# A change to a kernel

A Trainium2 kernel in raw Bass. Each change is traced through the code before it is run; then its result is given, and at the end why.

## The inputs

From the reference program:

~~~python
D_MODEL = 1024
BATCH = 1
SEQ = 512
DEPTH = 1
HEAD_DIM = 64
FOX_HEADS = 8
SB_HEADS = 4
POOL_GROUPS = 4
POOL_WINDOWS = (2, 4, 8, 16)
POOL_GROUP_DIM = 64
FOX_W = FOX_HEADS * HEAD_DIM
SB_W = SB_HEADS * HEAD_DIM
POOL_W = POOL_GROUPS * POOL_GROUP_DIM
D_MIX = FOX_W + POOL_W + SB_W
Q_BLOCK = 128
EPS = 1e-6
NEG = -1e30
IN_SPLITS = (
    FOX_W, FOX_W, FOX_W, FOX_W,
    FOX_HEADS,
    POOL_W, POOL_W,
    SB_W, SB_W, SB_W, SB_W,
)
D_IN = sum(IN_SPLITS)
DEPTH_2 = 2
N_A_LAYERS = DEPTH_2 // 2
N_B_LAYERS = DEPTH_2 - N_A_LAYERS
M_HEADS = 4
M_DV = D_MODEL // M_HEADS
M_DK = M_DV // 2
M_CHUNK = 64
GATE_CAP = 15.0
M_QK_W = M_HEADS * M_DK
M_V_W = M_HEADS * M_DV
M_IN_COLS = 2 * M_QK_W + 2 * M_V_W + 2 * M_HEADS
M_SPLITS = [M_QK_W, 2 * M_QK_W, 2 * M_QK_W + M_V_W, 2 * M_QK_W + 2 * M_V_W, 2 * M_QK_W + 2 * M_V_W + M_HEADS]
A_HEAD_DIM = 64
A_Q_HEADS = D_MODEL // A_HEAD_DIM
A_KV_HEADS = 4
A_GROUP = A_Q_HEADS // A_KV_HEADS
WINDOW = 128
PLE_DIM = 256
def setup_inputs(seed=0):
    out = dict(first_inputs(seed))
    for name, value in second_inputs(seed + 1).items():
        if name != "x":
            out[name + "_2"] = value
    return out
def setup_inputs(seed=0):
    import zlib
    import numpy as np
    out = dict(_drawn_inputs(seed))
    spreads = {}
    factors = {'norm_g': 4.388,
     'q_norm_g': 31.036,
     'k_norm_g': 26.308,
     'pool_scale': 22.882,
     'a_b_igate_2': 200.0,
     'a_head_norm_g_2': 200.0,
     'kv_b_2': 8.0,
     'b_b_q_2': 47.857,
     'b_sinks_2': 8.0,
     'b_b_o_2': 4.247,
     'ple_b_gate_2': 8.0,
     'a_b_fgate_2': 8.0}
    for name, (base, spread) in spreads.items():
        noise = np.random.default_rng([zlib.crc32(name.encode()), seed]).standard_normal(out[name].shape)
        drawn = base * np.exp(spread * noise) if base else spread * noise
        out[name] = __import__('jax').numpy.asarray(drawn.astype(out[name].dtype))
    for name, factor in factors.items():
        out[name] = (out[name] * factor).astype(out[name].dtype)
    return out
~~~

## The kernel

This version passes the check below. Parts that the changes do not touch are left out, as marked.

~~~python
from contextlib import ExitStack
import numpy as np
import concourse.bass as bass
from concourse import mybir
F32 = mybir.dt.float32
F32R = mybir.dt.float32r
I32 = mybir.dt.int32
BF16 = mybir.dt.bfloat16
ACT = mybir.ActivationFunctionType
ALU = mybir.AluOpType
P = 128
T = 512
NT = T // P
D = 1024
KD = D // P
D_FF = 4 * D
HALF_FF = D_FF // 2 // P
HD = 64
FOX_HEADS, SB_HEADS, POOL_GROUPS = 8, 4, 4
M_HEADS, M_DK, M_DV = 4, 128, 256
Q_HEADS = 16
POOL_WINDOWS = (2, 4, 8, 16)
PAD = POOL_WINDOWS[-1]
ROPE_DIM, ROPE_THETA = 16, 500000.0
ALPHA = float((2 * 2) ** 0.25)
EPS, LN_EPS, CAP = 1e-6, 1e-5, 15.0
QK_SCALE = HD ** -0.5
NEG = -1e30
RAW_SLOTS, W_SLOTS = 2, 4
X_PARTS = 4
WOVEN = 3
ACC = 4
PACKED_AT = {0: 0, 1: T, 3: T + 3 * P, 2: 2 * T}
# ... lines 34 to 41 stand in the diff
PHASES += [("rope3", 10, 1, "act"), ("v3", 2, 1, "act"), ("out3", 8, 1, "dve")]
PHASES += [(n.format(1), t, b, e) for n, t, b, e in _MLP]
class Phase:
    def __init__(self, first, tiles, per_tile, act_before, dve_before, reader):
        self.first, self.tiles, self.per_tile, self.reader = first, tiles, per_tile, reader
        self.blocks = int(tiles * per_tile)
        self.last = first + self.blocks
        self.act_before, self.dve_before = act_before, dve_before
        self.before = act_before if reader == "act" else dve_before
# ... lines 51 to 53 left out
    for name, tiles, per_tile, reader in PHASES:
        ph = out[name] = Phase(block, tiles, per_tile, act, dve, reader)
        ph.bank_read = dict(held)
# ... lines 57 to 62 left out
PLAN, N_BLOCKS = plan()
# ... lines 64 to 66 left out
    half = ROPE_DIM // 2
# ... lines 68 to 80 left out
    count = np.minimum(np.arange(PAD)[None, None, :] + 1.0, window[:, :, None])
# ... lines 82 to 94 left out
    at, cols = {}, []
    for name, a in parts.items():
        a = np.asarray(a, np.float32)
        at[name] = (sum(x.shape[1] for x in cols), a.shape[1])
# ... lines 99 to 127 left out
def build(nc, x, weights, constants, params, positions, ple_in, out):
    with ExitStack() as ctx:
        def sb(name, shape, dt=F32, where=None):
            if where is None:
                return ctx.enter_context(nc.sbuf_tensor(name, shape, dt, side="right"))
            return where.enter_context(nc.sbuf_tensor(name, shape, dt, side="left"))
        def sem(name):
            return ctx.enter_context(nc.semaphore(name))
        X = sb("X", [P, KD, T])
        A_hi = sb("A_hi", [P, KD, T], F32R, ctx)
        A_lo = sb("A_lo", [P, KD, T], F32R, ctx)
        W_raw = sb("W_raw", [P, RAW_SLOTS, KD * P])
        W_hi = sb("W_hi", [P, W_SLOTS, KD * P], F32R, ctx)
        W_lo = sb("W_lo", [P, W_SLOTS, KD * P], F32R, ctx)
        CONST = sb("CONST", [P, CONSTANTS.shape[1]])
        PARAM = sb("PARAM", [P, N_PARAMS])
        SUM, SQSUM = sb("SUM", [P, T]), sb("SQSUM", [P, T])
        SQ = sb("SQ", [P, 2, T])
        MEAN = sb("MEAN", [P, T])
        COS, SIN = sb("COS", [P, T]), sb("SIN", [P, T])
        MIX = sb("MIX", [P, 2, T])
        SMALL = sb("SMALL", [P, 64])
        NEG_SINK = sb("NEG_SINK", [P, Q_HEADS])
        GK = sb("GK", [P, 1])
        EPS_COL = sb("EPS_COL", [P, 2])
        HOLD, HOLD_ACT = sb("HOLD", [1, 1 + W_SLOTS]), sb("HOLD_ACT", [1, 20])
        IDENT_B, FOX_MASK_B = sb("IDENT_B", [P, P], BF16), sb("FOX_MASK_B", [P, P], BF16)
        BEFORE_B, PAST_B = sb("BEFORE_B", [P, P], BF16), sb("PAST_B", [P, P], BF16)
# ... lines 156 to 162 stand in the diff
                R_hi, R_lo = sb("R_hi", [P, KD, T], F32R, sub), sb("R_lo", [P, KD, T], F32R, sub)
                RSTD = sb("RSTD", [P, T], F32, sub)
                POS_I = sb("POS_I", [1, T], I32, sub)
                POS_F = sb("POS_F", [1, T], F32, sub)
            G1 = sb("G1", [P, 8, T], F32, part)
            with ExitStack() as sub:
                NEG_C = sb("NEG_C", [P, FOX_HEADS, T], BF16, sub)
                with ExitStack() as prelude:
                    FF = sb("FF", [FOX_HEADS, 3, T], F32, prelude)
                    FF_PART = sb("FF_PART", [FOX_HEADS, 3, T], BF16, prelude)
                    WIN = sb("WIN", [P, 2, PAD + T], F32, prelude)
                    POOLED = sb("POOLED", [P, 2, T], F32, prelude)
                PR, PT = sb("PR", [P, 2, T], F32, sub), sb("PT", [P, 2, T], F32, sub)
                O_T = sb("O_T", [P, NT, P], F32, sub)
            with ExitStack() as sub:
                ATT = sb("ATT", [P, 2, PACKED], F32, sub)
# ... lines 179 to 182 left out
        with ExitStack() as part:
            MQK = sb("MQK", [P, 8, T], F32, part)
# ... lines 185 to 209 left out
        PS = ctx.enter_context(nc.psum_tensor("PS", [P, 8, T], F32))
        def const(name, width=None, row=slice(None), skip=0):
            at, full = CONST_AT[name]
            return CONST[row, at + skip:at + skip + (width or full)]
        def param(name, i=0, rows=slice(None)):
            at = PARAM_AT[name][0]
            return PARAM[rows, at + i:at + i + 1]
# ... lines 217 to 220 left out
        w_hi, w_lo = sem("w_hi"), sem("w_lo")
        raw_hi, raw_lo = sem("raw_hi"), sem("raw_lo")
        block_done = sem("block_done")
        sums_read = {"act": sem("sums_read_act"), "dve": sem("sums_read_dve")}
        by_act, by_dve = sums_read["act"], sums_read["dve"]
# ... lines 226 to 235 left out
        turned = sem("turned")
        v_ready = sem("v_ready")
# ... lines 238 to 240 left out
        mix_ready = sem("mix_ready")
        gated = sem("gated")
        embedded = sem("embedded")
        proj_part = sem("proj_part")
        pos_float, pos_wide = sem("pos_float"), sem("pos_wide")
# ... lines 246 to 252 stand in the diff
            sem("m_" + n) for n in ("tanh", "capped", "soft", "log_f", "shifted", "rows", "cols_turned", "cols"))
        m_spread, m_dec, m_scored, m_w, m_weighed, m_den_read, m_var, m_sd, m_normed, m_turned = (
            sem("m_" + n) for n in ("spread", "dec", "scored", "w", "weighed", "den_read", "var", "sd", "normed", "turned"))
        late_gates = sem("late_gates")
# ... lines 257 to 280 left out
                return h * self.width(v) if self.paired else 0
        def fox_keys(i):
# ... lines 283 to 288 stand in the diff
        def sum_columns(p):
            return SMALL[:, 16 + 8 * (p % 2):24 + 8 * (p % 2)]
# ... lines 291 to 295 left out
        def packed_scores(h, j=None, skip=0):
            banks = PS[:, 3:6, :] if h % 2 == 0 else PS[:, 0:3, :]
            flat = banks.rearrange("p b t -> p (b t)")
            return flat[:, 0:PACKED] if j is None else flat[:, PACKED_AT[j] + skip:PACKED_AT[j] + T - j * P]
        def packed(buffer, slot, j=None, skip=0, width=None):
            if j is None:
                return buffer[:, slot, :]
            at = PACKED_AT[j] + skip
            return buffer[:, slot, at:at + (width or T - j * P - skip)]
# ... lines 305 to 308 left out
        TURNED_BANK = [0, 1, 2, 4, 5, 3, 6, 7]
        def mixed1(k):
            return QK[:, k, :] if not isinstance(k, int) or k < 4 else G1[:, k, :]
# ... lines 312 to 319 left out
            def wait(self):
                n = self.n
                if self.loop is not None:
                    n = self.start + (self.n - self.start) + self.loop * self.per
                self.eng.wait_ge(self.s, n)
# ... lines 325 to 352 left out
            def split(n, s, use):
                r = s % RAW_SLOTS
                pool.wait_ge(w_in[r], 16 * (use + 1))
                if not early(n, W_SLOTS):
                    pool.wait_ge(block_done, n - W_SLOTS + 1)
                pool.tensor_tensor(HOLD[:, 1 + s:2 + s], HOLD[:, 0:1], HOLD[:, 0:1], ALU.add)
                pool.tensor_scalar(W_hi[:, s, :], W_raw[:, r, :], 1.0, 1.0, ALU.mult, ALU.mult).then_inc(w_hi, 1)
                pool.wait_ge(w_hi, n + 1)
                pool.tensor_tensor(W_lo[:, s, :], W_raw[:, r, :], W_hi[:, s, :].bitcast(F32),
                                   ALU.subtract).then_inc(w_lo, 1)
# ... lines 363 to 373 left out
        def _(pe):
            def product(phase, hi, lo, ready, ready_at, beside=None, woven=False,
# ... lines 376 to 401 left out
                def tile(i, j):
# ... lines 403 to 413 left out
                    for b in range(per):
                        slot = (ph.first + j * per + b) % W_SLOTS
                        pe.wait_ge(w_lo, i * per + (ph.first + b + 1))
                        for k in range(KD):
# ... lines 418 to 424 left out
                            done = pe.matmul(PS[:, bank, :], W_hi[:, slot, w], lo[:, kk, :], start=False, stop=last)
# ... lines 426 to 428 left out
                grouped(pe, ph.tiles, tile, ACC)
                if beside:
# ... lines 431 to 444 stand in the diff
            def angles():
                pe.wait_ge(pos_float, 1)
                pe.wait_ge(mix_ready, KD)
                pe.matmul(PS[:, 6, :], const("one", row=slice(0, 1)), POS_F[:], start=True, stop=True).then_inc(pos_wide, 1)
            def norm_columns(source, bank):
                for t in range(NT):
                    mm = pe.matmul(PS[:, bank, t:t + 1], source[:, t * P:t * P + P], const("mean", 1), start=True,
# ... lines 452 to 505 left out
            def head_norm(i):
                if i == 0:
                    pe.wait_ge(c_rest, 16)
                pe.wait_ge(qk_sq, i + 1)
                if i >= 2:
# ... lines 511 to 522 stand in the diff
                    first, width = S.keys(i)
                    if v >= 2:
                        pe.wait_ge(S.exped, 2 * (v - 1))
                    for h in range(2):
                        half = slice(h * HD, h * HD + HD)
                        pe.matmul(PS[:, score_bank(v, h), 0:width], queries(p)[half, i * P:i * P + P],
                                  keys_of(p)[half, first:first + width], start=True, stop=False)
                    mw = min(mask.shape[1], width)
                    for h in range(2):
                        bank = score_bank(v, h)
                        if log_gates is not None:
                            pe.matmul(PS[:, bank, 0:width], ONE_B[:], log_gates(p, h)[:, 0:width], start=False, stop=False)
                        mm = pe.matmul(PS[:, bank, width - mw:width], IDENT_B[:], mask[:, mask.shape[1] - mw:], start=False,
                                       stop=True)
                    mm.then_inc(S.scored, 1)
# ... lines 538 to 540 left out
                def transposes(v, n, heads):
# ... lines 542 to 544 left out
                    for h in heads:
                        for j in range(S.width(v) // P):
                            at = S.at(v, h) + j * P
                            mm = pe.transpose(PS[:, 6 + n % 2, at:at + P], PR_[:, n % 2, at:at + P], const("ident"))
                    mm.then_inc(S.turned, 1)
                def weigh(v, n, heads):
                    p, i = v // NT, v % NT
                    keys_from, width = S.keys(i)
# ... lines 553 to 558 stand in the diff
                            at = S.at(v, h) + j * P
                            mm = pe.matmul(PS[:, p % 2, i * P + h * HD:i * P + h * HD + HD], PT_[:, n % 2, at:at + P],
                                           values(p, keys_from // P + j)[:, half], start=j == 0, stop=(j + 1) * P == width)
                    mm.then_inc(S.weighed, 1)
# ... lines 563 to 568 stand in the diff
                        if before:
                            weigh(*before)
                        before = v, n, heads
                    if v + 2 < S.steps:
# ... lines 573 to 601 stand in the diff
                            pe.matmul(packed_scores(h, j, (i - j) * P), const("minus_one"), packed(SP_T, h % 2, i), start=False,
# ... lines 603 to 645 stand in the diff
                for t in range(NT):
                    for r in range(2):
                        mm = pe.transpose(PS[:, 6, (t * 2 + r) * M_HEADS:(t * 2 + r + 1) * M_HEADS],
# ... lines 649 to 664 left out
                def scores(h):
                    if h:
                        pe.wait_ge(m_w, h)
                    for j in range(NT):
                        mm = pe.matmul(packed_scores(1, j), MQK[:, 2 * h + 1, j * P:j * P + P], MQK[:, 2 * h, j * P:T],
                                       start=j != 3, stop=True, skip_group_check=True)
                    mm.then_inc(m_scored, 1)
# ... lines 672 to 711 left out
            def from_a(phase, stage, beside=None, woven=False, between=None):
                product(phase, A_hi, A_lo, a_lo, KD * A_STAGE[stage], beside=beside, woven=woven,
                        between=between)
# ... lines 715 to 739 left out
            def rope_swap(i):
# ... lines 741 to 744 left out
                pe.matmul(PS[:, beside_bank(i), :], const("rope"), RAWQ[:, i % 2, :], start=True,
# ... lines 746 to 761 stand in the diff
            from_a("v2", "x1", turn_values("v2", 6))
# ... lines 763 to 787 left out
        def _(act):
            own = Own(act, act_own)
            held, tables = [0], [8]
            def sums(phase, step):
                ph = PLAN[phase]
                def tile(i, j):
                    act.wait_ge(block_done, (i + 1) * int(ph.per_tile) + ph.first)
                    step(i, PS[:, j % ACC, :], ph.before + i)
                grouped(act, ph.tiles, tile, ACC)
            def split(source, k, stage, ready, at):
                act.wait_ge(ready, at)
                act.activation(A_hi[:, k, :], source, ACT.Copy).then_inc(a_hi, 1)
# ... lines 800 to 816 left out
            def first_norm():
# ... lines 818 to 829 left out
                act.activation(SMALL[:, 48:52], PS[:, 5, 0:NT], ACT.Sqrt, bias=EPS_COL[:, 0:1]).then_inc(sd_ready, 1)
                for k in range(KD):
                    split(MIX[:, k % 2, :], k, 0, mix_ready, k + 1)
# ... lines 833 to 839 stand in the diff
                if i >= 2:
                    act.wait_ge(qk_normed, i - 1)
                act.activation(MIX[:, i % 2, :], PS[:, 4 + i % 2, :], ACT.Sqrt, bias=EPS_COL[:, 0:1]).then_inc(qk_sd, 1)
            def head_squares(i):
                act.wait_ge(by_dve, i + 1)
                if i >= 2:
# ... lines 846 to 856 stand in the diff
                        if n < 8:
# ... lines 858 to 865 stand in the diff
                    act.activation(PX[:, i - 4, PAD:], bank, ACT.Copy).then_inc(by_act, 1)
            def values(at_v, bias=False):
                def step(i, bank, at):
                    if i >= 2:
                        act.wait_ge(turned, at_v + i - 1)
                    if bias:
# ... lines 872 to 878 stand in the diff
                def step(i, bank, at):
# ... lines 880 to 886 stand in the diff
                    act.activation(A_hi[:, p, :], MIX[:, 0, :], ACT.Copy).then_inc(a_hi, 1)
                def exponent(v, n, h):
# ... lines 889 to 892 left out
                    act.activation(PR_[:, n % 2, at:at + width], PS[:, score_bank(v, h), 0:width], ACT.Exp,
                                   bias=SMALL[:, 2 * i + h:2 * i + h + 1],
# ... lines 895 to 901 left out
                before = None
                for v in range(S.steps):
                    p, i = v // NT, v % NT
# ... lines 905 to 910 stand in the diff
                        before = v, n, heads
                    if mixed_at is not None:
# ... lines 913 to 923 left out
            def stick_breaking():
                def softplus(h):
                    z = packed(ATT, h % 2)
                    own(act.activation(z, z, ACT.Exp, scale=-1.0))
                    own.wait()
                    act.activation(z, z, ACT.Ln, bias=1.0).then_inc(sb_soft, 1)
                def magnitude(h):
                    act.wait_ge(sb_scored, h + 1)
                    if h >= 2:
                        act.wait_ge(sb_weighed, h - 1)
                    own(act.activation(packed(ATT, h % 2), packed_scores(h), ACT.Abs))
                    own.wait()
# ... lines 936 to 964 stand in the diff
                act.wait_ge(by_act, PLAN["qk2"].act_before + 1)
                act.activation(MG[:, 1, :], MG[:, 0, :], ACT.Tanh, scale=1.0 / CAP).then_inc(m_tanh, 1)
                act.wait_ge(m_capped, 1)
                fg = slice(32, 32 + M_HEADS)
# ... lines 969 to 1053 left out
            def rope(i, bank, at):
                if i >= 2:
                    act.wait_ge(roped, i - 1)
                act.activation(RAWQ[:, i % 2, :], bank, ACT.Identity, bias=param("b_rope", i)).then_inc(by_act, 1)
# ... lines 1058 to 1064 stand in the diff
                act.wait_ge(fox_rows, 3)
# ... lines 1066 to 1076 stand in the diff
            for k in range(KD):
                split(X[:, k, :], k, 2, by_dve, PLAN["out1"].before + k + 1)
            qk_into = into(lambda i: MQK[:, 2 * i if i < M_HEADS else 2 * (i - M_HEADS) + 1, :], ACT.Copy)
# ... lines 1080 to 1107 left out
        def _(dve):
            own = Own(dve, dve_own)
            def low_part(k, stage_at, source):
                dve.wait_ge(a_hi, k + (stage_at + 1))
                dve.tensor_tensor(A_lo[:, k, :], source, A_hi[:, k, :].bitcast(F32), ALU.subtract).then_inc(a_lo, 1)
# ... lines 1113 to 1119 stand in the diff
                dve.wait_ge(zeroed, 1)
            def angles():
# ... lines 1122 to 1204 left out
            def fox_qk():
                for i in range(8):
                    dve.wait_ge(qk_sd, i + 1)
                    own(dve.reciprocal(MIX[:, i % 2, :], MIX[:, i % 2, :]))
                    own.wait()
# ... lines 1210 to 1220 stand in the diff
                    bank = score_bank(v, 0)
                    dve.wait_ge(S.scored, v + 1)
# ... lines 1223 to 1241 left out
                def outputs(p):
# ... lines 1243 to 1250 left out
                    dve.tensor_tensor(O_[:].rearrange("p t (h c) -> p (t h) c", h=2),
                                      PS[:, p % 2, :].rearrange("p (n c) -> p n c", c=HD),
                                      total.unsqueeze(2).broadcast_to([P, 2 * NT, HD]), ALU.mult).then_inc(S.o_read, 1)
                def mix(p):
                    if not gate:
# ... lines 1256 to 1264 stand in the diff
                    maxima(v)
                    if i == NT - 1 and not gate:
# ... lines 1267 to 1269 left out
                    before = next(((v, n, heads) for n, heads in S.groups(v) if n % 2), None)
# ... lines 1271 to 1274 left out
                    if i == 0 and p >= 2 and not gate:
                        low_part(p - 2, a_at, MIX[:, 0, :])
                if before:
                    copy(*before)
# ... lines 1279 to 1290 stand in the diff
                for s in range(steps):
                    rows = slice(HD, P) if s == steps - 1 else slice(0, P)
                    own.wait()
                    own(dve.tensor_tensor(WIN[rows, dst, PAD:], src[rows, PAD:], src[rows, PAD - 2 ** s:PAD + T - 2 ** s],
                                          ALU.add))
                    src, dst = WIN[:, dst, :], 1 - dst
# ... lines 1297 to 1305 left out
                own.wait()
                dve.tensor_tensor(POOLED[:, c, :], POOLED[:, c, :], PX[:, c, PAD:], ALU.subtract).then_inc(pooled, 1)
# ... lines 1308 to 1314 stand in the diff
                    if h >= 2:
                        dve.wait_ge(sb_summed, h - 1)
                    dve.scalar_tensor_tensor(out=packed(SP_T, h % 2), in0=packed_scores(h), scalar=0.0, in1=packed(ATT, h % 2),
                                             op0=ALU.max, op1=ALU.add).then_inc(sb_sp1, 1)
                    dve.wait_ge(sb_sp1, h + 1)
                    for j in range(NT):
                        diagonal = packed(SP_T, h % 2, j)[:, 0:P]
                        dve.tensor_tensor(diagonal, diagonal, const("before_mul"), ALU.mult).then_inc(sb_sp, 1)
# ... lines 1323 to 1343 stand in the diff
                def add_square_to(i):
# ... lines 1345 to 1485 left out
                def mix(f):
                    dve.wait_ge(m_turned, f + 1)
                    mix_slot(f, 24)
                    dve.scalar_tensor_tensor(out=MIX[:, f % 2, :], in0=PS[:, TURNED_BANK[f], :], scalar=param("head_g", f),
                                             in1=O2[:, f, :], op0=ALU.mult, op1=ALU.mult).then_inc(mix_ready, 1)
# ... lines 1491 to 1523 left out
                dve.tensor_copy(IDENT_B[:], const("ident"))
# ... lines 1525 to 1531 left out
            values1 = lambda i: V1[:, :, i, :]
            prepare()
            first_norm()
# ... lines 1535 to 1551 stand in the diff
            residual("out1")
# ... lines 1553 to 1571 left out
def _blocks(w):
    k, m = w.shape
    if m % P:
        w = np.concatenate([w, np.zeros((k, P - m % P), w.dtype)], 1)
        m = w.shape[1]
    return w.reshape(k // D, KD, P, m // P, P).transpose(3, 0, 2, 1, 4).reshape(-1, P, D)
def _columns(v):
    return np.asarray(v).reshape(-1, P).T
def lay_out(a):
# ... lines 1581 to 1583 left out
    fq, fk, fv, fg, ff, px, pg, sq, sk, sv, sg = (wi[:, s:e] for s, e in zip(edges[:-1], edges[1:]))
    wm = a["a_w_in_2"][0]
    gates2 = np.zeros((D, P), wm.dtype)
# ... lines 1587 to 1593 stand in the diff
        half = D_FF // 2
        for s in (0, half):
# ... lines 1596 to 1604 left out
    def col(v, at=0):
# ... lines 1606 to 1651 left out
~~~

## The check

Each version is built for the chip and then run in the instruction-level simulator with its race detector on. The run must end, and the outputs must be finite and agree with the reference within bounds. A version can fail by a data race, a semaphore race, a deadlock, NaN or inf, wrong values, a read of memory that it has not written, or a refusal by the build. The simulator fills memory that was never written with NaN and refuses most reads of bytes that still belong to an earlier tile.

## Change 1, to the kernel above

~~~diff
--- before.py
+++ after.py
@@ -34,8 +34,8 @@
 PACKED = 2 * T + 2 * P
 _MLP = [("up{0}a", 16, 1, "act"), ("down{0}a", 8, 2, "dve"), ("up{0}b", 16, 1, "act"), ("down{0}b", 8, 2, "dve"),
         ("proj{0}", 8, 0.25, "act"), ("gate{0}", 8, 1, "act")]
-PHASES = [("qk1", 8, 1, "dve"), ("sbpool1", 7, 1, "act"), ("v1", 6, 1, "act"),
-          ("silu1", 6, 1, "act"), ("late1", 2, 1, "act"), ("out1", 8, 1, "dve"),
+PHASES = [("qk1", 8, 1, "dve"), ("sbfg1", 11, 1, "act"), ("v1", 4, 1, "act"),
+          ("late1", 6, 1, "act"), ("out1", 8, 1, "dve"),
           ("qk2", 9, 1, "act"), ("v2", 8, 1, "act"), ("o2", 8, 1, "act"),
           ("out2", 8, 1, "dve")]
 PHASES += [(n.format(0), t, b, e) for n, t, b, e in _MLP]
@@ -156,7 +156,7 @@
         BAND_MASK_B, ONE_B = sb("BAND_MASK_B", [P, 2 * P], BF16), sb("ONE_B", [P, P], BF16)
         with ExitStack() as part:
             QK = sb("QK", [P, 8, T], F32, part)
-            SBQ, SBK = sb("SBQ", [P, SB_HEADS, T], F32, part), sb("SBK", [P, 2, T], F32, part)
+            SBQ, SBK = sb("SBQ", [P, 2, T], F32, part), sb("SBK", [P, 2, T], F32, part)
             PX = sb("PX", [P, 2, PAD + T], F32, part)
             V1 = sb("V1", [P, NT, 6, P], F32, part)
             with ExitStack() as sub:
@@ -246,7 +246,7 @@
         angle_ready, angle_done = sem("angle_ready"), sem("angle_done")
         qk_sq, qk_ms, qk_sd, qk_normed = sem("qk_sq"), sem("qk_ms"), sem("qk_sd"), sem("qk_normed")
         fox_soft, fox_rows, fox_gates_in = sem("fox_soft"), sem("fox_rows"), sem("fox_gates_in")
-        pooled, pool_done = sem("pooled"), sem("pool_done")
+        pooled, pool_done, pool_read = sem("pooled"), sem("pool_done"), sem("pool_read")
         sb_scored, sb_soft, sb_sp1, sb_sp, sb_summed, sb_att, sb_weighed = (
             sem("sb_" + n) for n in ("scored", "soft", "sp1", "sp", "summed", "att", "weighed"))
         m_tanh, m_capped, m_soft, m_log_f, m_shifted, m_rows, m_cols_turned, m_cols = (
@@ -283,6 +283,8 @@
             return 0, (i + 1) * P
         def swa_keys(i):
             return (0, P) if i == 0 else ((i - 1) * P, 2 * P)
+        def turned_bank(S, p):
+            return 7 if S is FOX and p == S.pairs - 1 else p % 2
         FOX, SWA = Attention("fox", 4, False, fox_keys), Attention("swa", 8, True, swa_keys)
         def score_bank(v, h):
             return 2 + 2 * (v % 2) + h
@@ -431,14 +433,15 @@
                     beside(ph.tiles - 1)
             def beside_bank(i):
                 return 4 + i % 2
-            def turn_values(phase, at):
+            def turn_values(phase, at, bank=None):
                 ph = PLAN[phase]
                 def turn(i):
                     pe.wait_ge(by_act, ph.before + i + 1)
                     if i >= 2:
                         pe.wait_ge(v_ready, at + i - 1)
+                    b = beside_bank(i) if bank is None else bank
                     for t in range(NT):
-                        mm = pe.transpose(PS[:, beside_bank(i), t * P:t * P + P], SQ[:, i % 2, t * P:t * P + P],
+                        mm = pe.transpose(PS[:, b, t * P:t * P + P], SQ[:, i % 2, t * P:t * P + P],
                                           const("ident"))
                     mm.then_inc(turned, 1)
                 return turn
@@ -511,12 +514,13 @@
                     pe.wait_ge(qk_sd, i - 1)
                 pe.matmul(PS[:, beside_bank(i), :], const("head_mean"), SQ[:, i % 2, :], start=True,
                           stop=True).then_inc(qk_ms, 1)
-            def softmax_attention(S, stage, queries, keys_of, values, mask, mixed_before, log_gates=None, last=None):
+            def softmax_attention(S, stage, queries, keys_of, values, mask, mixed_before, log_gates=None,
+                                  behind_first=lambda: None, behind_last=lambda: None):
                 PR_, PT_, O_ = stage
                 def turn_outputs(p):
                     pe.wait_ge(S.o_read, p + 1)
                     for t in range(NT):
-                        mm = pe.transpose(PS[:, p % 2, t * P:t * P + P], O_[:, t, :], const("ident"))
+                        mm = pe.transpose(PS[:, turned_bank(S, p), t * P:t * P + P], O_[:, t, :], const("ident"))
                     mm.then_inc(S.pair_turned, 1)
                 def scores(v):
                     p, i = v // NT, v % NT
@@ -553,6 +557,10 @@
                     read(n)
                     if n % S.per_pair == 0 and p >= 2:
                         pe.wait_ge(mix_ready, mixed_before + p - 1)
+                    if S is FOX and n == 0:
+                        pe.wait_ge(v_ready, NT)
+                    if S is FOX and n == S.per_pair:
+                        pe.wait_ge(by_act, PLAN["late1"].before + 1)
                     for h in heads:
                         half = slice(h * HD, h * HD + HD)
                         for j in range(width // P):
@@ -563,6 +571,7 @@
                 before = None
                 scores(0)
                 scores(1)
+                behind_first()
                 for v in range(S.steps):
                     for n, heads in S.groups(v):
                         transposes(v, n, heads)
@@ -573,29 +582,50 @@
                         scores(v + 2)
                     if v % NT == 2 and v > NT:
                         turn_outputs(v // NT - 1)
-                if last:
-                    last()
                 weigh(*before)
+                behind_last()
                 turn_outputs(S.pairs - 1)
             def pool_product():
                 for c in range(2):
                     pe.wait_ge(pooled, c + 1)
                     at = PARAM_AT["w_pool"][0] + c * P
-                    pe.matmul(PS[:, 6 + c, :], PARAM[:, at:at + P], POOLED[:, c, :], start=True,
+                    pe.matmul(PS[:, 2 + c, :], PARAM[:, at:at + P], POOLED[:, c, :], start=True,
                               stop=True).then_inc(pool_done, 1)
-            def stick_scores(h):
-                if h == 1:
-                    pe.wait_ge(mix_ready, KD + FOX_HEADS // 2)
-                elif h >= 2:
-                    pe.wait_ge(sb_att, h - 1)
-                for j in range(NT):
-                    mm = pe.matmul(packed_scores(h, j), SBK[:, h // 2, j * P:j * P + P], SBQ[:, h, j * P:T],
-                                   start=j != 3, stop=True, skip_group_check=True)
-                mm.then_inc(sb_scored, 1)
+            def late_tile(i, bank):
+                ph = PLAN["late1"]
+                slot = (ph.first + i) % W_SLOTS
+                pe.wait_ge(w_lo, ph.first + i + 1)
+                for k in range(KD):
+                    w = slice(k * P, k * P + P)
+                    pe.matmul(PS[:, bank, :], W_hi[:, slot, w], A_hi[:, k, :], start=k == 0, stop=False)
+                    pe.matmul(PS[:, bank, :], W_lo[:, slot, w], A_hi[:, k, :], start=False, stop=False)
+                    done = pe.matmul(PS[:, bank, :], W_hi[:, slot, w], A_lo[:, k, :], start=False, stop=k == KD - 1)
+                done.then_inc(block_done, 1)
+            def turn_late_values(i):
+                pe.wait_ge(by_act, PLAN["late1"].before + i + 1)
+                for t in range(NT):
+                    mm = pe.transpose(PS[:, 6 + i, t * P:t * P + P], SQ[:, i, t * P:t * P + P], const("ident"))
+                mm.then_inc(turned, 1)
+            def behind_fox_scores():
+                turn_values("v1", 0, 0)(NT - 1)
+                late_tile(0, 1)
+            def behind_fox():
+                pool_product()
+                late_tile(1, 6)
             def stick_breaking():
-                def sums(h, tiles=range(NT)):
+                def scores(c):
+                    if c == 0:
+                        pe.wait_ge(mix_ready, KD + 3)
+                        pe.wait_ge(pool_read, 2)
+                    for j in range(NT):
+                        for h in (2 * c, 2 * c + 1):
+                            half = slice(h % 2 * HD, h % 2 * HD + HD)
+                            mm = pe.matmul(packed_scores(h, j), SBK[half, c, j * P:j * P + P], SBQ[half, c, j * P:T],
+                                           start=j != 3, stop=True, skip_group_check=True)
+                    mm.then_inc(sb_scored, 1)
+                def sums(h):
                     pe.wait_ge(sb_sp, NT * (h + 1))
-                    for j in tiles:
+                    for j in range(NT):
                         pe.matmul(packed_scores(h, j), const("minus_later"), packed(SP_T, h % 2, j), start=False, stop=True,
                                   skip_group_check=True)
                         for i in range(j + 1, NT):
@@ -603,43 +633,37 @@
                                       stop=True, skip_group_check=True)
                         mm = pe.matmul(packed_scores(h, j)[:, 0:P], IDENT_B[:], BEFORE_B[:], start=False, stop=True,
                                        skip_group_check=True)
-                    if tiles[-1] == NT - 1:
-                        mm.then_inc(sb_summed, 1)
-                def gate(i):
-                    ph = PLAN["late1"]
-                    slot = (ph.first + i) % W_SLOTS
-                    pe.wait_ge(w_lo, ph.first + i + 1)
-                    if i:
-                        pe.wait_ge(by_act, ph.before + i)
-                    for k in range(KD):
-                        w = slice(k * P, k * P + P)
-                        pe.matmul(PS[:, 7, :], W_hi[:, slot, w], A_hi[:, k, :], start=k == 0, stop=False)
-                        pe.matmul(PS[:, 7, :], W_lo[:, slot, w], A_hi[:, k, :], start=False, stop=False)
-                        done = pe.matmul(PS[:, 7, :], W_hi[:, slot, w], A_lo[:, k, :], start=False, stop=k == KD - 1)
-                    done.then_inc(block_done, 1)
-                def weigh(h):
-                    c, half = h // 2, slice(h % 2 * HD, h % 2 * HD + HD)
-                    pe.wait_ge(sb_att, h + 1)
+                    mm.then_inc(sb_summed, 1)
+                def weigh(c):
+                    pe.wait_ge(sb_att, 2 * c + 2)
                     for j in range(NT):
-                        mm = pe.matmul(PS[half, 6 + c, j * P:T], V1[:, j, 4 + c, half], packed(ATT, h % 2, j),
-                                       start=j == 0, stop=j == NT - 1, skip_group_check=True)
+                        for h in (2 * c, 2 * c + 1):
+                            half = slice(h % 2 * HD, h % 2 * HD + HD)
+                            mm = pe.matmul(PS[half, 6 + c, j * P:T], V1[:, j, 4 + c, half], packed(ATT, h % 2, j),
+                                           start=j == 0, stop=j == NT - 1, skip_group_check=True)
                     mm.then_inc(sb_weighed, 1)
-                stick_scores(1)
+                late = PLAN["late1"].before
+                scores(0)
+                turn_late_values(0)
+                pe.wait_ge(mix_ready, KD + FOX_HEADS // 2)
+                turn_late_values(1)
+                pe.wait_ge(v_ready, 5)
+                late_tile(2, 6)
+                pe.wait_ge(v_ready, 6)
+                late_tile(3, 7)
                 sums(0)
-                sums(1, range(0, 1))
+                sums(1)
+                pe.wait_ge(by_act, late + 3)
                 weigh(0)
-                stick_scores(2)
-                sums(1, range(1, NT))
-                gate(0)
+                scores(1)
+                pe.wait_ge(by_act, late + 4)
+                late_tile(4, 7)
+                pe.wait_ge(mix_ready, KD + 5)
+                late_tile(5, 6)
+                sums(2)
+                sums(3)
+                pe.wait_ge(by_act, late + 5)
                 weigh(1)
-                stick_scores(3)
-                sums(2)
-                gate(1)
-                sums(3, range(0, 1))
-                pe.wait_ge(by_act, PLAN["late1"].before + 2)
-                weigh(2)
-                sums(3, range(1, NT))
-                weigh(3)
             def memory_columns():
                 pe.wait_ge(v_ready, 14)
                 pe.wait_ge(m_rows, 1)
@@ -746,16 +770,16 @@
                           stop=True).then_inc(rope_swapped, 1)
             raw_product()
             angles()
-            from_a("sbpool1", "norm", lambda i: [head_norm(i), head_norm(i + 1)] if i % 2 == 0 else None)
-            from_a("v1", "norm", turn_values("v1", 0))
-            from_a("silu1", "norm", lambda i: pool_product() if i == 3 else None)
+            from_a("sbfg1", "norm", lambda i: [head_norm(i), head_norm(i + 1)] if i in (0, 2, 4, 6) else None)
+            turn_v1 = turn_values("v1", 0)
+            from_a("v1", "norm", lambda i: turn_v1(i) if i < NT - 1 else None)
             pe.wait_ge(fox_gates_in, 48)
-            pe.wait_ge(v_ready, 6)
+            pe.wait_ge(v_ready, 2)
             pe.wait_ge(qk_normed, 8)
             pe.wait_ge(by_act, PLAN["late1"].before)
             softmax_attention(FOX, (PR, PT, O_T), lambda p: QK[:, p, :], lambda p: QK[:, p + 4, :],
                               lambda p, j: V1[:, j, p, :], FOX_MASK_B, KD, lambda p, h: NEG_C[:, p * 2 + h, :],
-                              last=lambda: stick_scores(0))
+                              behind_first=behind_fox_scores, behind_last=behind_fox)
             stick_breaking()
             from_a("out1", "mixed1")
             from_a("qk2", "x1", woven=True)
@@ -833,7 +857,7 @@
             def take_fox_gates(bank):
                 act.activation(FF[:, 0, :], bank[0:FOX_HEADS], ACT.Identity, bias=param("b_f", 0, slice(0, FOX_HEADS))).then_inc(by_act, 1)
             def fox_gates():
-                act.wait_ge(by_act, PLAN["sbpool1"].act_before + 1)
+                act.wait_ge(by_act, PLAN["sbfg1"].act_before + 1)
                 log_one_plus_exp(FF[:, 1, :], FF[:, 0, :]).then_inc(fox_soft, 1)
             def head_sd(i):
                 act.wait_ge(qk_ms, i + 1)
@@ -846,11 +870,13 @@
                     act.wait_ge(qk_ms, i - 1)
                 act.activation(SQ[:, i % 2, :], QK[:, i, :], ACT.Square).then_inc(qk_sq, 1)
             def gates_sb_pool(i, bank, at):
-                if i == 0:
+                if not isinstance(i, int) or i >= 7:
+                    act.activation(G1[:, i - 7, :], bank, ACT.Copy).then_inc(by_act, 1)
+                elif i == 0:
                     take_fox_gates(bank)
                 else:
                     sb_pool(i - 1, bank, at)
-                if i % 2 == 0:
+                if i in (0, 2, 4, 6):
                     for n in (i, i + 1):
                         head_sd(n)
                     for n in (i + 2, i + 3):
@@ -858,8 +884,7 @@
                             head_squares(n)
             def sb_pool(i, bank, at):
                 if i < 2:
-                    act.activation(SBQ[0:HD, 2 * i, :], bank[0:HD], ACT.Copy, scale=QK_SCALE)
-                    act.activation(SBQ[HD:P, 2 * i + 1, :], bank[HD:P], ACT.Copy, scale=QK_SCALE).then_inc(by_act, 1)
+                    act.activation(SBQ[:, i, :], bank, ACT.Copy, scale=QK_SCALE).then_inc(by_act, 1)
                 elif i < 4:
                     act.activation(SBK[:, i - 2, :], bank, ACT.Copy).then_inc(by_act, 1)
                 else:
@@ -872,7 +897,7 @@
                         act.activation(SQ[:, i % 2, :], bank, ACT.Identity, bias=param("b_v", i)).then_inc(by_act, 1)
                     else:
                         act.activation(SQ[:, i % 2, :], bank, ACT.Copy).then_inc(by_act, 1)
-                        if at_v == 0 and i == 3:
+                        if at_v == 0 and i == 2:
                             fox_gate_rows()
                 return step
             def into(dst, func, bias=None):
@@ -880,7 +905,7 @@
                     b = {} if bias is None else {"bias": param(bias, i)}
                     act.activation(dst(i), bank, func, **b).then_inc(by_act, 1)
                 return step
-            def softmax_attention(S, stage, mixed_at=None):
+            def softmax_attention(S, stage, mixed_at=None, behind_first=lambda: None):
                 PR_, PT_ = stage
                 def mixed(p):
                     act.wait_ge(mix_ready, p + (mixed_at + 1))
@@ -905,6 +930,8 @@
                     for n, heads in S.groups(v):
                         for h in heads:
                             exponent(v, n, h)
+                            if v == 0 and h == 1:
+                                behind_first()
                             if before and before[1] % 2 == 0:
                                 copy(*before)
                             before = None
@@ -936,29 +963,44 @@
                 def weights(h):
                     act.wait_ge(sb_summed, h + 1)
                     act.activation(packed(ATT, h % 2), packed_scores(h), ACT.Exp).then_inc(sb_att, 1)
-                def read_gate(i):
+                def softplus_pair(c):
+                    act.wait_ge(sb_scored, c + 1)
+                    if c:
+                        act.wait_ge(sb_weighed, c)
+                    for h in (2 * c, 2 * c + 1):
+                        z = packed(ATT, h % 2)
+                        own(act.activation(z, packed_scores(h), ACT.Abs))
+                        own.wait()
+                        own(act.activation(z, z, ACT.Exp, scale=-1.0))
+                    own.wait()
+                    for h in (2 * c, 2 * c + 1):
+                        z = packed(ATT, h % 2)
+                        act.activation(z, z, ACT.Ln, bias=1.0).then_inc(sb_soft, 1)
+                def late_gates_in(at, gates):
                     ph = PLAN["late1"]
-                    act.wait_ge(block_done, ph.first + i + 1)
-                    act.activation(G1[:, 6 + i, :], PS[:, 7, :], ACT.Copy).then_inc(by_act, 1)
-                for h in (0, 1):
-                    magnitude(h)
-                    softplus(h)
+                    for i in range(2):
+                        act.wait_ge(block_done, ph.first + at + i + 1)
+                        act.activation(G1[:, gates + i, :], PS[:, (6, 7)[(i + at // 4) % 2], :], ACT.Copy).then_inc(by_act, 1)
+                    act.wait_ge(by_act, ph.before + at + 2)
+                    act.activation(G1[:, gates:gates + 2, :], G1[:, gates:gates + 2, :], ACT.Silu).then_inc(late_gates, 1)
+                late_value(1)
+                softplus_pair(0)
+                late_gates_in(2, 6)
                 weights(0)
-                magnitude(2)
                 weights(1)
-                softplus(2)
-                read_gate(0)
-                magnitude(3)
-                softplus(3)
-                read_gate(1)
+                softplus_pair(1)
+                late_gates_in(4, 4)
+                for k in range(4):
+                    split(mixed1(k), k, 1, mix_ready, KD + k + 1)
                 weights(2)
-                for k in range(6):
-                    split(mixed1(k), k, 1, mix_ready, KD + k + 1)
                 weights(3)
-                act.wait_ge(by_act, PLAN["late1"].before + 2)
-                act.activation(G1[:, 6:8, :], G1[:, 6:8, :], ACT.Silu).then_inc(late_gates, 1)
-                for k in (6, 7):
-                    split(mixed1(k), k, 1, mix_ready, KD + k + 1)
+                for k, count in ((4, 6), (5, 7), (6, 5), (7, 8)):
+                    split(mixed1(k), k, 1, mix_ready, KD + count)
+            def late_value(i):
+                ph = PLAN["late1"]
+                act.wait_ge(turned, 3 + i)
+                act.wait_ge(block_done, ph.first + i + 1)
+                act.activation(SQ[:, i, :], PS[:, (1, 6)[i], :], ACT.Copy).then_inc(by_act, 1)
             def memory_gates_in(bank):
                 act.activation(MG[:, 0, :], bank[0:36], ACT.Identity, bias=param("b_gates", 0, slice(0, 36))).then_inc(by_act, 1)
             def memory_gates():
@@ -1058,7 +1100,9 @@
             first_norm()
             for n in (0, 1):
                 head_squares(n)
-            sums("sbpool1", gates_sb_pool)
+            sums("sbfg1", gates_sb_pool)
+            act.wait_ge(by_act, PLAN["v1"].before)
+            act.activation(G1[:, 0:4, :], G1[:, 0:4, :], ACT.Silu).then_inc(late_gates, 1)
             fox_gates()
             def fox_gate_rows():
                 act.wait_ge(rows_zeroed, 1)
@@ -1066,11 +1110,9 @@
                 for part in range(3):
                     act.dma_start(NEG_C[part:part + 1, :, :], FF_PART[:, part, :]).then_inc(fox_gates_in, 16)
             sums("v1", values(0))
-            sums("silu1", into(lambda i: G1[:, i, :], ACT.Silu))
             act.wait_ge(fox_gates_in, 48)
-            act.wait_ge(pool_done, 2)
             load_table(ACT.Exp)
-            softmax_attention(FOX, (PR, PT))
+            softmax_attention(FOX, (PR, PT), behind_first=lambda: late_value(0))
             stick_breaking()
             angles()
             act.wait_ge(block_done, PLAN["out1"].last)
@@ -1113,7 +1155,6 @@
             def prepare():
                 dve.memset(MEAN[:], 1.0).then_inc(ones_set, 1)
                 dve.memset(PX[:, :, 0:PAD], 0.0)
-                dve.memset(SBQ[:], 0.0)
                 dve.memset(HOLD_ACT[:], 0.0)
                 dve.memset(EPS_COL[:, 1:2], LN_EPS)
                 dve.memset(EPS_COL[:, 0:1], EPS).then_inc(zeroed, 1)
@@ -1210,11 +1251,11 @@
                     g = GK[:, 0:1] if i < 4 else param("k_norm_g")
                     dve.scalar_tensor_tensor(out=QK[:, i, :], in0=QK[:, i, :], scalar=g, in1=MIX[:, i % 2, :],
                                              op0=ALU.mult, op1=ALU.mult).then_inc(qk_normed, 1)
-            def store_values(at_v, n, dst, start=0):
+            def store_values(at_v, n, dst, start=0, bank=lambda i: 4 + i % 2):
                 for i in range(start, n):
                     dve.wait_ge(turned, at_v + i + 1)
-                    dve.tensor_copy(dst(i), PS[:, 4 + i % 2, :].rearrange("p (t f) -> p t f", t=NT)).then_inc(v_ready, 1)
-            def softmax_attention(S, PT_, O_, a_at=None, gate=None):
+                    dve.tensor_copy(dst(i), PS[:, bank(i), :].rearrange("p (t f) -> p t f", t=NT)).then_inc(v_ready, 1)
+            def softmax_attention(S, PT_, O_, a_at=None, gate=None, before_last=lambda: None):
                 def maxima(v):
                     p, i, width = v // NT, v % NT, S.width(v)
                     raw, neg = SMALL[:, 32 + 2 * (v % 2):34 + 2 * (v % 2)], SMALL[:, 2 * i:2 * i + 2]
@@ -1256,9 +1297,9 @@
                         dve.wait_ge(a_lo, p + a_at)
                     dve.wait_ge(S.pair_turned, p + 1)
                     if gate:
-                        dve.tensor_tensor(mixed1(p), PS[:, p % 2, :], gate(p), ALU.mult).then_inc(mix_ready, 1)
+                        dve.tensor_tensor(mixed1(p), PS[:, turned_bank(S, p), :], gate(p), ALU.mult).then_inc(mix_ready, 1)
                     else:
-                        dve.tensor_copy(MIX[:, 0, :], PS[:, p % 2, :]).then_inc(mix_ready, 1)
+                        dve.tensor_copy(MIX[:, 0, :], PS[:, turned_bank(S, p), :]).then_inc(mix_ready, 1)
                 before = None
                 for v in range(S.steps):
                     p, i = v // NT, v % NT
@@ -1279,12 +1320,13 @@
                 if not gate:
                     low_part(S.pairs - 2, a_at, MIX[:, 0, :])
                 outputs(S.pairs - 1)
+                before_last()
                 mix(S.pairs - 1)
                 if not gate:
                     low_part(S.pairs - 1, a_at, MIX[:, 0, :])
             def pool(c):
                 if c == 0:
-                    dve.wait_ge(by_act, PLAN["v1"].act_before)
+                    dve.wait_ge(by_act, PLAN["sbfg1"].act_before + 7)
                     own(dve.memset(WIN[:, :, 0:PAD], 0.0))
                 src, dst = PX[:, c, :], 0
                 steps = POOL_WINDOWS[2 * c + 1].bit_length() - 1
@@ -1308,7 +1350,8 @@
             def pool_outputs():
                 for c in range(2):
                     dve.wait_ge(pool_done, c + 1)
-                    own(dve.tensor_scalar(PX[:, c, PAD:], PS[:, 6 + c, :], param("pool_scale", c), None, ALU.mult))
+                    dve.tensor_scalar(PX[:, c, PAD:], PS[:, 2 + c, :], param("pool_scale", c), None,
+                                      ALU.mult).then_inc(pool_read, 1)
             def stick_breaking():
                 def softplus(h):
                     dve.wait_ge(sb_soft, h + 1)
@@ -1323,21 +1366,23 @@
                 def low(k):
                     low_part(k, KD, mixed1(k))
                 def mix(c):
-                    dve.wait_ge(sb_weighed, 2 * c + 2)
-                    dve.wait_ge(late_gates, 1)
+                    dve.wait_ge(sb_weighed, c + 1)
                     dve.tensor_tensor(mixed1(6 + c), PS[:, 6 + c, :], G1[:, 6 + c, :], ALU.mult).then_inc(mix_ready, 1)
                 softplus(0)
                 softplus(1)
+                dve.wait_ge(late_gates, 2)
+                mix(0)
+                softplus(2)
+                softplus(3)
+                for k in range(4):
+                    low(k)
+                dve.wait_ge(late_gates, 3)
+                dve.wait_ge(pool_read, 2)
                 for c in range(2):
                     dve.tensor_tensor(mixed1(4 + c), PX[:, c, PAD:], G1[:, 4 + c, :], ALU.mult).then_inc(mix_ready, 1)
-                softplus(2)
-                softplus(3)
-                for k in range(6):
+                for k in range(4, 7):
                     low(k)
-                for c in range(2):
-                    mix(c)
-                    if c:
-                        low(6)
+                mix(1)
                 low(7)
             def residual(phase, n=None, scale=None, bias=None):
                 ph = PLAN[phase]
@@ -1535,17 +1580,16 @@
             dve.wait_ge(pos_wide, 1)
             dve.tensor_scalar(SIN[:], PS[:, 6, :], const("inv_freq"), None, ALU.mult)
             fox_qk()
+            fox_gates()
             store_values(0, 1, values1)
-            fox_gates()
-            store_values(0, 3, values1, 1)
             pool(0)
-            store_values(0, 5, values1, 3)
+            store_values(0, 2, values1, 1)
             pool(1)
-            store_values(0, 6, values1, 5)
-            pool_outputs()
-            own.wait()
-            dve.wait_ge(by_act, PLAN["late1"].before)
-            softmax_attention(FOX, PT, O_T, gate=lambda p: G1[:, p, :])
+            store_values(0, 3, values1, 2)
+            store_values(0, 4, values1, 3, lambda i: 0)
+            dve.wait_ge(late_gates, 1)
+            softmax_attention(FOX, PT, O_T, gate=lambda p: G1[:, p, :], before_last=pool_outputs)
+            store_values(0, 6, values1, 4, lambda i: 2 + i)
             stick_breaking()
             own.wait()
             angles()
@@ -1587,7 +1631,7 @@
     gates2[:, 0:4] = wm[:, 3072:3076]
     gates2[:, 32:36] = wm[:, 3076:3080]
     q_cols = np.concatenate([np.arange(h * HD, h * HD + HD) for h in Q_ORDER])
-    stream = [_blocks(w) for w in (fq, fk, ff, sq, sk, px, fv, sv, fg, pg, sg, a["w_out"][0], gates2,
+    stream = [_blocks(w) for w in (fq, fk, ff, sq, sk, px, fg, fv, sv, sg, pg, a["w_out"][0], gates2,
                                    wm[:, 0:3072], a["a_w_out_2"][0])]
     def mlp(l):
         up, down = a["mlp_w_up_2"][l], a["mlp_w_down_2"][l]
~~~

### Trace

1. Hunks in order.
- PHASES: sbpool1 (7), v1 (6), silu1 (6), late1 (2) become sbfg1 (11), v1 (4), late1 (6).
- SBQ shrinks from four slots to two. The semaphore `pool_read` is added. `turned_bank` sends the last FOX pair to bank 7.
- PE: `turn_values` takes a bank. Attention gains `behind_first` and `behind_last`, plus waits on `v_ready` and `by_act` in `weigh`. The pool product moves to banks 2 and 3. `late_tile` and `turn_late_values` use banks 1, 6 and 7. Stick-breaking runs in head pairs. The wait before FOX drops from `v_ready` 6 to 2.
- ACT: fox gates go raw to G1 0..3, then one Silu. `late_value` goes to SQ; `softplus_pair` and `late_gates_in` are new.
- DVE: the SBQ memset goes, `store_values` takes a bank, pool outputs move behind FOX, and the stick order changes.
- Host: the weight stream is reordered.

2. Block and `by_act` counts. Old blocks up to out1: 8+7+6+6+2 = 29. New: 8+11+4+6 = 29. The stream ff, sq, sk, px is 1+2+2+2 = 7 tiles, then fg 4, fv 4, sv 2, sg 2, pg 2, which matches sbfg1 11, v1 4, late1 6. qk1 is read by DVE, so `PLAN["late1"].before` = 11+4 = 15. In `gates_sb_pool`, tile 0 is the fox gate, 1..6 are sb and pool, and 7..10 write G1 0..3, one increment each. `grouped` is left out, so how i looks inside a loop is not judged. Counts close.

3. SBQ without zeroing. Each tile i < 2 now writes all 128 partitions of `SBQ[:, i, :]`. The scores read `SBK[half, c, ...]` against `SBQ[half, c, ...]`, both on the same 64 partitions, so the zeros are no longer needed. Closed by `half = slice(h % 2 * HD, h % 2 * HD + HD)` on both operands.

4. v1 values and bank reuse. `turn(i)` writes `beside_bank(i)`: tile 0 bank 4, tile 1 bank 5, tile 2 bank 4; tile 3 is written in `behind_first` to bank 0. `turn(2)` waits for `v_ready` 1, so tile 0 has left bank 4. Its DVE reader is `store_values(0, 3, values1, 2)`, from `PS[:, 4 + i % 2, :]` = bank 4, and it raises `v_ready` to 3.
Next on PE come `pe.wait_ge(v_ready, 2)`, `qk_normed` 8 and `by_act` 15, then `scores(0)` and `scores(1)`. `score_bank(1, 0)` = 2+2·1+0 = 4, so `scores(1)` starts a matmul in bank 4.
Question: does anything place the DVE copy of tile 2 before it?

5. Test of that question, wait by wait.
- DVE order is `fox_qk`, `fox_gates`, store 0, `pool(0)`, store 1, `pool(1)`, store 2, store 3. `v_ready` 2 comes from store 1, with all of `pool(1)` still ahead of store 2.
- `qk_normed` 8 comes from `fox_qk`, earlier still. `fox_gates_in` 48 follows ACT's wait on `fox_rows` 3, raised around DVE's `fox_gates`, also earlier.
- `by_act` 15 comes from ACT's v1 tile 3, whose only added wait is `turned` 2, a PE increment.
- In `scores(v)` the `exped` wait applies only for v >= 2. The body from `p, i = v // NT, v % NT` to `mm.then_inc(S.scored, 1)` is printed in full and has no other wait.
- `pe.wait_ge(v_ready, NT)` stands in `weigh` for n = 0, after `scores(1)`.

So DVE's read of bank 4 and PE's write of bank 4 are unordered. The Trainium skill's PSUM page says hardware does not arbitrate a bank shared by TensorE and VectorE and raises a collision. The old wait on 6 covered this. This is a data race.

6. Bank 0 and bank 1 during FOX. Tile 3's transpose goes to bank 0; `weigh` at n = 0 waits `v_ready` 4, so DVE has read it. `late_tile(0, 1)` uses bank 1, read by `late_value(0)` (`by_act` 16); `weigh` at n = `S.per_pair` waits `late1.before + 1` = 16. SQ slot 0 was last used by tile 2, and `late_value(0)` waits `turned` 3. Closed by those waits.

7. Behind FOX. `pool_product` writes banks 2 and 3, last holding step 14's scores, already exponentiated before its transposes. DVE reads them and raises `pool_read`; `scores(0)` of stick-breaking waits `pool_read` 2. It also waits `mix_ready` KD+3, which frees bank 0 (pair 2). Bank 1 (pair 3) was read by `outputs(3)`, whose `o_read` is waited for in `turn_outputs(3)`. Pair 3 is turned into bank 7, past its last copy. Closed.

8. Bank 6 after FOX. `behind_fox` runs `late_tile(1, 6)`, which finishes in bank 6. Its reader is ACT `late_value(1)`: `PS[:, (1, 6)[i], :]` = bank 6, raising `by_act` to 17, placed after ACT's whole FOX attention. On PE, `scores(0)` is followed by `turn_late_values(0)`, which waits `by_act` >= 15+0+1 = 16 and transposes into `PS[:, 6 + i, ...]` = bank 6.
Is 17 reached by another path? The PE waits in between are `o_read`, `mix_ready` KD+3 and `pool_read` 2. All are raised by DVE, from work that does not depend on `late_value(1)`. The value 16 was raised at step 0 of FOX. So PE may overwrite tile 1's result before or during ACT's read. This is a second unordered pair.

9. Remaining late tiles. `turn_late_values(1)` waits `by_act` 17 and `mix_ready` KD+4, so bank 7 is free. `late_tile(2, 6)` and `(3, 7)` wait `v_ready` 5 and 6, raised by `store_values(0, 6, values1, 4, lambda i: 2 + i)` from banks 6 and 7. `late_gates_in(2, 6)` reads 6 then 7; `late_gates_in(4, 4)` has at // 4 = 1 and reads 7 then 6, matching `late_tile(4, 7)` and `(5, 6)`. `weigh(0)` waits `late + 3`, `late_tile(4, 7)` waits `late + 4`, `late_tile(5, 6)` waits KD+5, and `weigh(1)` waits `late + 5`. Closed.

10. Mix order and possible cycles. DVE raises KD+5 for slot 6, KD+6 and KD+7 for 4 and 5, and KD+8 for 7; ACT's pairs `((4, 6), (5, 7), (6, 5), (7, 8))` agree. DVE's `low(6)` needs ACT's split of 6, which needs KD+5, already given; ACT's split of 7 waits for DVE `mix(1)`, which needs `sb_weighed` 2 and so ACT's `weights(3)`, issued earlier. ACT splits 0..3 into A_hi only after `late_gates_in(4, 4)` has waited for the last late tile. No cycle appears.

11. Weighing. The counts, stream and stick schedule hold. Two orderings do not. The first met is `scores(1)` against DVE's tile 2 copy in bank 4, where `v_ready` 2 stands and tile 2 raises 3. The later one is `turn_late_values(0)` against `late_value(1)` in bank 6. Stale values would follow only where timing lets the overwrite land first, so the forecast is a data race reported by the detector.

Verdict before the run: it fails with a data race (chance of passing: 8 in 100).

### Result

The version failed with a data race.

~~~text
PsumBankConflict: PSUM bank conflict (core 0): PE WRITE(PS) and the earlier DVE READ(PS) both use PSUM bank 4, partitions 0-31, and nothing orders them: the earlier instruction is DVE instruction #99 and engine PE is only synchronized with DVE instructions through #90.
Prior Instruction I-9008 : DVE TensorCopy wait:S[turned]>=3 out=[dt.float32@V1_set+256:[[3072, 128], [768, 4], [1, 128]]] in=[dt.float32@PS_set+2048:[[4096, 128], [1, 512]]]  update:S[v_ready]++1
Current Instruction I-881 :  PE Matmult out=[dt.float32@PS_set+2048:[[4096, 128], [1, 256]]] in=[dt.float32@QK_set+2048:[[4096, 64], [1, 256]], dt.float32@QK_set+128:[[4096, 64], [1, 128]]] start_tensor_calc=True stop_tensor_calc=False tile_size=(64, 128) tile_position=(0, 0) 
~~~

## Trying a fix

Step 5 found this: I-881 is the bank 4 matmul of scores(1), and DVE #99 is the tile 2 copy that raises v_ready to 3, past pe.wait_ge(v_ready, 2). Step 8's bank 6 slip, where by_act 17 is needed, is mended too.

~~~diff
--- before.py
+++ after.py
@@ -603,5 +603,5 @@
                 done.then_inc(block_done, 1)
             def turn_late_values(i):
-                pe.wait_ge(by_act, PLAN["late1"].before + i + 1)
+                pe.wait_ge(by_act, PLAN["late1"].before + 2)
                 for t in range(NT):
                     mm = pe.transpose(PS[:, 6 + i, t * P:t * P + P], SQ[:, i, t * P:t * P + P], const("ident"))
@@ -775,5 +775,5 @@
             from_a("v1", "norm", lambda i: turn_v1(i) if i < NT - 1 else None)
             pe.wait_ge(fox_gates_in, 48)
-            pe.wait_ge(v_ready, 2)
+            pe.wait_ge(v_ready, 3)
             pe.wait_ge(qk_normed, 8)
             pe.wait_ge(by_act, PLAN["late1"].before)
~~~

Count 3 comes from the third transpose, issued before the wait, so it frees bank 4 without a cycle. Count 17 comes from late_value(1), which ACT runs before waiting for sb_scored, and it frees bank 6 before turn_late_values(0). Neither wait needs later PE work. The remaining risk is a third hidden fault, likely in left-out lines or in reused memory such as POOLED; the printed bank orders close, so passing is likely. Chance of passing: 83 in 100.

The patched version passed the check.

The pass confirms both waits together; neither was tested alone, and no chip ran the patched version. The patch cures both races. The wait on 3 also holds `scores(0)`, whose banks 2 and 3 do not need it, giving up that overlap with the tile 2 copy; a wait inside `scores` at v = 1 would keep it. The forecast's "Count 3 comes from the third transpose" is loose: `store_values` raises it, after its copy.

## Why change 1 failed

The rule, from the message and the PSUM page: two engines on one bank and quadrant must be ordered. Before the change `pe.wait_ge(v_ready, 6)` gave that order for the copies out of banks 4 and 5. The second race falls under the same rule: before another engine writes the bank again, its write must be ordered after the last reader, by this wait or by another; the increment of an earlier tile's reader does not give that.

A chip is exposed too: the skill page says hardware does not arbitrate, raises `PSUM_COLLISION`, and colliding reads return wrong data; not run.

The trace in hindsight. The forecast before the change's run was right. Steps 4 and 5 decided it, naming the same bank, copy and matmul as the message.

Step 11 is false in "Stale values would follow only where timing lets the overwrite land first": per the PSUM page an overlapping read also returns wrong data. Step 5's "raised around DVE's `fox_gates`" rests on left-out lines, but the message, with PE synchronized only through #90, settles that no other wait covers #99.

Step 8's second race, in bank 6, also stands in the failing code; the check stopped before it, so no run showed it. The patched version lacks it: `turn_late_values` waits `PLAN["late1"].before + 2` = 17, the increment of `late_value(1)`.

To carry over. When a change lowers a semaphore wait that guarded PSUM banks, or gives a bank a new use, list each bank and quadrant the next writes touch, find its last access by another engine, and check that this wait or some other chain of waits puts the write after it.
